# A change to a kernel

A Trainium2 kernel in Tile. Each change is traced through the code before it is run; then its result is given, and at the end why.

## The inputs

From the reference program:

~~~python
D_MODEL = 1024
BATCH = 1
SEQ = 256
DEPTH = 2
MIX_WIDTH = D_MODEL
M_HEADS = 4
M_HEAD_DIM = (MIX_WIDTH // 2) // M_HEADS
M_WIDTH = M_HEADS * M_HEAD_DIM
A_HEADS = 8
A_HEAD_DIM = (MIX_WIDTH - M_WIDTH) // A_HEADS
A_WIDTH = A_HEADS * A_HEAD_DIM
D_FF = 4 * D_MODEL
CONV_WIDTH = 5
M_CHUNK = 64
DILATED_PATTERNS = ((128, 1), (512, 4), (2048, 16))
BAND_BLOCK = 64
ROPE_THETA = 10000.0
NORM_EPS = 1e-6
NEG_INF = -1e30
IN_SPLITS = (M_WIDTH, M_WIDTH, M_WIDTH, M_WIDTH, 2 * M_HEADS, 2 * M_HEADS, A_WIDTH, A_WIDTH, A_WIDTH)
IN_WIDTH = 4 * M_WIDTH + 4 * M_HEADS + 3 * A_WIDTH
N_MIXERS = 2
POOL_WINDOWS = (2, 4, 8, 16)
POOL_GROUPS = len(POOL_WINDOWS)
POOL_GROUP_DIM = D_MODEL // POOL_GROUPS
N_HEADS = 16
N_KV_GROUPS = 4
HEADS_PER_GROUP = N_HEADS // N_KV_GROUPS
HEAD_DIM = D_MODEL // N_HEADS
Q_DIM = N_HEADS * HEAD_DIM
KV_DIM = N_KV_GROUPS * HEAD_DIM
N_BRANCHES = 3
IN_PROJ_DIM = Q_DIM + 2 * N_BRANCHES * KV_DIM + N_BRANCHES * N_HEADS
CMP_STRIDE = 16
def setup_inputs(seed=0):
    out = dict(first_inputs(seed))
    for name, value in second_inputs(seed + 1).items():
        if name != "x":
            out[name + "_2"] = value
    return out
def setup_inputs(seed=0):
    import zlib
    import numpy as np
    out = dict(_drawn_inputs(seed))
    spreads = {}
    factors = {'gate_i_b': 8.0,
     'head_norm_g': 3.848,
     'nsa_pe_k_2': 8.0,
     'nsa_w1_k_2': 3.085,
     'nsa_w2_k_2': 3.171,
     'nsa_pe_v_2': 3.909}
    for name, (base, spread) in spreads.items():
        noise = np.random.default_rng([zlib.crc32(name.encode()), seed]).standard_normal(out[name].shape)
        drawn = base * np.exp(spread * noise) if base else spread * noise
        out[name] = __import__('jax').numpy.asarray(drawn.astype(out[name].dtype))
    for name, factor in factors.items():
        out[name] = (out[name] * factor).astype(out[name].dtype)
    return out
~~~

## The kernel

This version passes the check below. Parts that the changes do not touch are left out, as marked.

~~~python
import math
from contextlib import ExitStack
import numpy as np
import concourse.bass as bass
import concourse.tile as tile
from concourse import mybir
from concourse.bass import ds
F32 = mybir.dt.float32
F32R = mybir.dt.float32r
BF16 = mybir.dt.bfloat16
I32 = mybir.dt.int32
AF = mybir.ActivationFunctionType
# ... lines 13 to 15 left out
KT = D // 128
# ... lines 17 to 41 left out
def _consts():
# ... lines 43 to 64 left out
    for g, w in enumerate(POOL_W):
# ... lines 66 to 101 left out
def wload(K, src, kt, n, cut=1):
# ... lines 103 to 109 left out
    K.line = [last] if K.line else []
    return v
def wsplit(K, v, kt, n, perm=None, cut=1):
# ... lines 113 to 116 left out
    for d, (h, l) in [(v[:, q], (hi[:, q], lo[:, q])) for q in part] if perm is None else [
# ... lines 118 to 120 left out
        with behind(K, list(K.hold) + K.hold_at.pop(K.loads - 1, [])):
            nc.scalar.activation(h, d, AF.Copy)
            K.lo.tensor_tensor(l, d, h.bitcast(F32), op=OP.subtract)
    return hi, lo
def behind(K, hold=None):
# ... lines 126 to 135 left out
class W:
    def __init__(self, K, src, kt, n, perm=None, per=None, cut=1):
# ... lines 138 to 140 left out
        for k0 in range(0, kt, per):
            q = min(per, kt - k0)
            self.parts.append(wsplit(K, wload(K, src[:, k0:k0 + q, :], q, n, cut), q, n, perm, cut))
# ... lines 144 to 146 left out
class Packed:
    def __init__(self, ap, per, k0=0, k1=None, n=slice(None)):
        self.ap, self.per, self.k0, self.n = ap, per, k0, n
    def __getitem__(self, at):
        _, k, n = at
        n = self.n if n == slice(None) else n
        b, o = divmod(self.k0 + k.start, self.per)
        q = k.stop - k.start
        if o + q > self.per:
            return Packed(self.ap, self.per, self.k0 + k.start, None, n)
# ... lines 157 to 160 left out
    nc.tensor.matmul(ps, l[0], r[0], start=start, stop=False)
    nc.tensor.matmul(ps, l[0], r[1], start=False, stop=False)
    nc.tensor.matmul(ps, l[1], r[0], start=False, stop=stop)
def bank(K, tag):
    return K.ps.tile([128, 512], F32, name=tag, tag=tag, bufs=K.banks[tag])
def any_bank(K):
    K.flip = not K.flip
    return bank(K, "mm" if K.flip else "mx")
def evac_hl(K, dst_hi, dst_lo, ps):
    return (K.nc.scalar.activation(dst_hi, ps, AF.Copy),
            K.nc.vector.tensor_tensor(dst_lo, ps, dst_hi.bitcast(F32), op=OP.subtract))
def transpose_hl(K, xT, src, t, nk, k0=0):
    for q in range(0, nk, 4):
        n = min(4, nk - q)
        ps = any_bank(K).rearrange("p (a b) -> p a b", a=4)
        for j in range(n):
            K.nc.tensor.transpose(ps[:, j, :], src[:, (q + j) * 128:(q + j + 1) * 128], K.ident)
        last = evac_hl(K, xT[:, k0 + q:k0 + q + n, 0, t * 128:(t + 1) * 128],
                       xT[:, k0 + q:k0 + q + n, 1, t * 128:(t + 1) * 128], ps[:, :n, :])
# ... lines 180 to 183 left out
def row_bc(K, pool, src, n, name=None, tag=None, tile=None):
# ... lines 185 to 188 left out
def rms_factor(K, x, fill=None):
# ... lines 190 to 195 left out
        K.last = [nc.scalar.activation(junk, x[:, h * 512:(h + 1) * 512], AF.Square, accum_out=ss[:, h:h + 1])]
# ... lines 197 to 205 left out
def layer_norm(K, pool, x, g, b, out, fill=None, done=None, hold=()):
# ... lines 207 to 209 left out
    with K.tc.high_priority():
# ... lines 211 to 219 left out
        for h in range(2):
            o = slice(h * 512, (h + 1) * 512)
            last = nc.vector.scalar_tensor_tensor(out[:, o], out[:, o], mv[:, 3:4], b[:, o], op0=OP.mult, op1=OP.add)
            if done is not None:
                done(h)
    return last
def out_rows(K, wo, yT, k0, nk, x, scale=None, ws=None, tiles=(0, 1)):
    ws = ws or [W(K, wo[:, q:q + 2, :], 2, 1024) for q in range(k0, k0 + nk, 2)]
    for t in tiles:
        for h in range(2):
            ps = bank(K, "mm")
            for n, w in enumerate(ws):
                gemm_tm(K, ps, w, h * 512, 512, yT, t, nk=2, k0=k0 + 2 * n, first=n == 0, last=n == len(ws) - 1)
# ... lines 233 to 252 left out
def gemm_cm(K, ps, w, c0, m, xT, nk=KT):
    for k in range(nk):
        mm3(K.nc, ps, w(k, c0, c0 + m), chan(xT, k), k == 0, k == nk - 1)
def gemm_tm(K, ps, w, c0, n, xT, t, nk=KT, k0=0, first=True, last=True):
    for k in range(nk):
        mm3(K.nc, ps, tok(xT, k0 + k, t), w(k, c0, c0 + n), first and k == 0, last and k == nk - 1)
# ... lines 259 to 261 left out
        K.nc.vector.scalar_tensor_tensor(o, o, scale, acc[t][h], op0=OP.mult, op1=OP.add)
# ... lines 263 to 265 left out
def down_chunk(K, acc, w, hT, nk, first, last, tiles=(0, 1)):
# ... lines 267 to 269 left out
def rope_cm(K, pool, ps, cos, sin, perm, out, name="rp", scale=1.0, tag="mm"):
    nc = K.nc
    n = ps.shape[1]
    if tag is None:
        sw = pool.tile([128, n], F32, name=name + "r", tag=name + "r", bufs=2)
        for q in range(4):
            nc.scalar.activation(sw[32 * q:32 * q + 32], ps[32 * (q ^ 1):32 * (q ^ 1) + 32], AF.Copy, scale=scale)
        nc.vector.scalar_tensor_tensor(out, ps, scale, cos, op0=OP.mult, op1=OP.mult)
# ... lines 278 to 281 left out
    nc.scalar.activation(raw, ps, AF.Copy, scale=scale)
# ... lines 283 to 293 left out
def dilated_half(K, pool, cst, qT, kT, v, yT, hq):
# ... lines 295 to 299 left out
    for hh in range(4):
        h = hq * 4 + hh
        pb = 64 * (h % 2)
        ps = bank(K, "acc")
# ... lines 304 to 316 left out
        else:
            nc.scalar.activation(pT, pt, AF.Copy)
# ... lines 319 to 327 left out
def rows_T(K, yT, src, nk, k0, tiles=(0, 1)):
    ps = bank(K, "mx")[:, :nk * 256].rearrange("p (k i) -> p k i", k=nk)
# ... lines 330 to 333 left out
    evac_hl(K, yT[:, k0:k0 + nk, 0, c], yT[:, k0:k0 + nk, 1, c], ps[:, :, c])
def conv_silu(K, pool, ps, taps, out):
    nc = K.nc
    y = pool.tile([128, 256], F32, name="cy", tag="rpr", bufs=2)
    nc.scalar.activation(out, ps, AF.Copy)
    nc.scalar.activation(y, out, AF.Copy, scale=taps(2))
# ... lines 340 to 347 left out
def gate_rows(K, pool, cst, gT, S):
    nc = K.nc
    ps = bank(K, "acc").rearrange("p (a b) -> p a b", a=2)
# ... lines 351 to 358 left out
    R = lambda q: gm if q == M else (ga if q < 4 else gb)[:36, q % 4, :]
    nc.gpsimd.memset(R(FC), 0.0)
    nc.gpsimd.memset(gm, 0.0)
    nc.vector.tensor_copy(R(LI), ps[:36, 0, :])
    nc.vector.tensor_copy(R(TMP2), ps[:36, 1, :])
    nc.scalar.activation(R(TMP), R(TMP2), AF.Abs)
    nc.scalar.activation(R(TMP), R(TMP), AF.Exp, scale=-1.0)
    nc.scalar.activation(R(TMP), R(TMP), AF.Ln, bias=1.0)
    nc.vector.tensor_scalar(R(LF), R(TMP2), 0.0, None, op0=OP.min)
    nc.vector.tensor_tensor(R(LF), R(LF), R(TMP), op=OP.subtract)
    for d in range(2):
        s = slice(32 * d, 32 * d + 4)
        v = (lambda a: a[s]) if d == 0 else (lambda a: a[s][:, ::-1])
        nc.vector.tensor_tensor_scan(v(R(FC)), v(one), v(R(LF)), 0.0, op0=OP.mult, op1=OP.add)
    nc.vector.tensor_tensor(R(G), R(LI), R(FC), op=OP.subtract)
    for d in range(2):
        s = slice(32 * d, 32 * d + 4)
        v = (lambda a: a[s]) if d == 0 else (lambda a: a[s][:, ::-1])
        nc.vector.tensor_tensor_scan(v(R(M)), v(one), v(R(G)), -BIG, op0=OP.mult, op1=OP.max)
    nc.vector.tensor_tensor(R(TMP), R(FC), R(M), op=OP.add)
    nc.scalar.activation(R(EN), R(TMP), AF.Exp, scale=-1.0)
    nc.vector.tensor_scalar(R(EN), R(EN), math.sqrt(128.0), None, op0=OP.mult)
    nc.vector.tensor_scalar(gm, gm, -1.0, None, op0=OP.mult)
    pt = bank(K, "acc")[:, :144].rearrange("p (q t c) -> p q t c", q=2, t=2)
    for q, src in enumerate((G, EN)):
        for t in range(2):
            nc.tensor.transpose(pt[:, q, t, :], R(src)[:, t * 128:(t + 1) * 128], K.ident[:36, :36])
    col = pool.tile([128, 2, 2, 36], F32, name="gcol", bufs=1)
    nc.vector.tensor_copy(col, pt)
    S.col, S.M = col, R(M)
def mlstm_head(K, pool, cst, qT, kT, v1, gs, S, yT, h):
# ... lines 390 to 415 left out
    for t in range(2):
# ... lines 417 to 429 left out
        nc.scalar.activation(o, po[:, 0, 0:128], AF.Copy, scale=dn[:, 0:1])
# ... lines 431 to 441 left out
def hybrid_layer(K, x, L, A, cst, prm, n2g, gbias, rs, wv, late, pool2, ahead):
    nc = K.nc
    w_in = rows_kt(A["w_in"][L])
    with ExitStack() as es:
# ... lines 446 to 452 left out
        def proj_tm(c, each):
            w = W(K, w_in[:, :, c:c + 512], KT, 512)
            for t in range(2):
                ps = bank(K, "mm")
# ... lines 457 to 459 left out
        for t in range(2):
            rms_scale(K, x[:, t, :], rs[t], g1, xn[:, t, :])
            K.hold = transpose_hl(K, xT, xn[:, t, :], t, KT)
            ps = bank(K, "mm")
            gemm_tm(K, ps, wv, 0, 512, xT, t)
            nc.scalar.activation(v1[:, t, :, 0:128], ps.rearrange("p (h d) -> p h d", h=4), AF.Copy)
# ... lines 466 to 468 left out
        ps = bank(K, "mm")[:16, :256]
        gemm_cm(K, ps, wg, 0, 16, xT)
        gT = pool.tile([16, 256], F32, name="gT")
        nc.scalar.activation(gT, ps, AF.Identity, bias=gbias[:, L:L + 1])
        S = Ctx()
        gate_rows(K, pool, cst, gT, S)
        K.hold = []
# ... lines 476 to 482 left out
        def mlstm_qk(n):
            w = W(K, w_in[:, :, n * 512:(n + 1) * 512], KT, 512) if n else wq
            for b in range(4):
                ps = bank(K, "mm")[:, :256]
# ... lines 487 to 494 left out
        def attn_qk(n, hq):
            c = (2064, 2576)[n] + hq * 256
            w = W(K, w_in[:, :, c:c + 256], KT, 256)
            for b in range(2):
                ps = bank(K, "mm")[:, :256]
                gemm_cm(K, ps, w, b * 128, 128, xT)
                rope_cm(K, pool, ps, cst("cos"), cst("sin"), cst("perm"), qk[n][:, hq * 2 + b, :],
                        scale=-0.125 if n == 0 else 1.0, tag=None if n else "mm")
# ... lines 503 to 509 left out
        proj_tm(3088, lambda t, ps: nc.scalar.activation(av[:, t, :], ps, AF.Copy))
# ... lines 511 to 524 left out
    for q in range(4):
        ps = bank(K, "acc").rearrange("p (k i) -> p k i", k=2)
# ... lines 527 to 530 left out
        for j in range(2):
            k = 2 * q + j
            g = n2g[:, L * 8 + k:L * 8 + k + 1]
            K.hold = [nc.scalar.activation(xT[:, k, 0, :], ps[:, j, :], AF.Copy, scale=g),
# ... lines 535 to 545 left out
        K.hold = K.hold if f == 0 else []
# ... lines 547 to 566 left out
    ahead = ahead(pool)
# ... lines 568 to 573 left out
    return rs, ahead
def pool_ahead(K, A, pool):
    nc = K.nc
    P = Ctx()
# ... lines 578 to 582 left out
    P.w = wsplit(K, raw, KT, 256)
    P.fg = row_bc(K, pool, A["final_g"], D, "fg")
    pc = pool.tile([128, C2.shape[1]], F32, name="poolc")
    nc.sync.dma_start(pc, A["c2"])
    P.amat = pc.rearrange("p (s g t) -> p s g t", s=2, g=4)
    P.g = row_bc(K, pool, A["ln_g_2"][0, 0], D, "lng")
    P.b = row_bc(K, pool, A["ln_b_2"][0, 0], D, "lnb")
    return P
def pool_mix(K, x, rs, P, pool):
    nc = K.nc
    (hi, lo), fg, amat, g, b = P.w, P.fg, P.amat, P.g, P.b
# ... lines 594 to 598 left out
    ps = [any_bank(K).rearrange("p (q t) -> p q t", q=2) for _ in range(4)]
# ... lines 600 to 604 left out
    K.hold = []
# ... lines 606 to 627 left out
        K.lo = nc.gpsimd
        for c, K.hold in zip((0, FF2), hold):
            w.append(W(K, wg[:, :, c:c + 256], KT, 256))
        K.lo = nc.vector
# ... lines 632 to 675 left out
        K.hold = []
# ... lines 677 to 682 left out
def causal_group(K, pool, diag, q, k, v, po, tiles):
# ... lines 684 to 686 left out
    for i in range(4):
        ps = pt = bank(K, "acc")
# ... lines 689 to 700 left out
        else:
            nc.scalar.activation(pT[:, c0:c1], pt[:, c0:c1], AF.Copy)
# ... lines 703 to 707 left out
def gated(K, pool, yg, po, r, first, tiles=(0, 1)):
# ... lines 709 to 711 left out
        K.nc.vector.tensor_tensor(yg, po, bc(r, 64), op=OP.mult)
        return
    tmp = pool.tile([128, 2, 4, 64], F32, name="ntmp", bufs=2)[:, s]
    K.nc.vector.tensor_tensor(tmp, po, bc(r, 64), op=OP.mult)
    K.nc.vector.tensor_tensor(yg, yg, tmp, op=OP.add)
def compressed_pair(K, pool, cst, qT, gp, kcb, vcb, gcol, yg, first):
    nc = K.nc
    ps = bank(K, "acc").rearrange("p (t a i n) -> p t a i n", t=2, a=2, i=4)
# ... lines 720 to 740 left out
    nc.scalar.activation(pcT, pt, AF.Copy)
# ... lines 742 to 748 left out
def nsa_layer(K, x, A, route):
    nc = K.nc
    with ExitStack() as es:
# ... lines 752 to 764 left out
        hold, K.hold = K.hold, []
# ... lines 766 to 768 left out
        def value(n, t):
            ps = bank(K, "mm")[:, :256]
            gemm_tm(K, ps, wkv[n], 256, 256, xT, t)
            nc.scalar.activation(vv[n][:, t].rearrange("p g d -> p (g d)"), ps, AF.Copy)
# ... lines 773 to 779 left out
        def keys(n):
            for b in range(2):
                ps = bank(K, "mm")[:, :256]
                gemm_cm(K, ps, wkv[n], b * 128, 128, xT)
                rope_cm(K, pool, ps, cos, sin, perm, kT[n][:, b, :], tag="mx")
        def gates():
            w = W(K, w_in[:, :, 2560:2608], KT, 48)
            ps = bank(K, "mm")[:48, :256]
# ... lines 788 to 794 left out
        def queries(gp):
            w = W(K, w_in[:, :, gp * 512:(gp + 1) * 512], KT, 512,
                  perm=lambda o: o.rearrange("p (i a d) -> p a i d", a=2, d=64))
            for i in range(4):
                ps = bank(K, "mm")[:, :256]
# ... lines 800 to 802 left out
        def hidden(n):
# ... lines 804 to 808 left out
            for q in range(2):
                ps = bank(K, "mm")[:, :256]
                gemm_cm(K, ps, w, n * 256 + q * 128, 128, xT)
                nc.scalar.activation(rb[:, q, :], ps, AF.Copy)
            blk = pool.tile([128, 16, 4, 15], F32, name="blk", bufs=1)
            for g in range(4):
                pd = bank(K, "mm")[:, :256]
# ... lines 816 to 824 left out
            ph = bank(K, "mm")[:, :60]
# ... lines 826 to 835 left out
        def compressed():
# ... lines 837 to 841 left out
            pk = bank(K, "mm")[:, :60]
# ... lines 843 to 849 left out
            for g in range(4):
                pv = bank(K, "mm")[:15, :64]
# ... lines 852 to 854 left out
        def causal(g, yg, first, tiles=(0, 1), branches=(0, 1)):
# ... lines 856 to 873 left out
        K.hold = []
# ... lines 875 to 896 left out
        S = Route(K, A) if route else None
# ... lines 898 to 904 left out
        self.tile, self.at = tile, 0
# ... lines 906 to 913 left out
class Route:
    def __init__(self, K, A):
        nc = K.nc
        self.K, self.off, n = K, {}, C4.shape[1]
# ... lines 918 to 921 left out
        K.line = [nc.sync.dma_start(self.w, A["router"])]
        self.cst = lambda q: ct[:O4[q][1], O4[q][0]:O4[q][0] + O4[q][2]]
        onsu = K.xp.tile([128, 256], F32R, name="onsu", tag="junk")
        self.on, self.su = onsu[:, :128], onsu[:, 128:]
        nc.scalar.activation(self.on, self.cst("su"), AF.Identity, scale=0.0, bias=1.0)
        nc.scalar.activation(self.su, self.cst("su"), AF.Copy)
# ... lines 928 to 930 left out
    def choose(self, x, t):
        K, nc, sc, w, xT, lg, rk, Q = self.K, self.K.nc, self.sc, self.w, self.xT, self.lg, self.rk, self.Q
        for q in range(2):
# ... lines 934 to 938 left out
            nc.scalar.activation(o, ps, AF.Copy)
        ps = bank(K, "acc")[:, :8]
# ... lines 941 to 959 left out
        K, nc, Q, m = self.K, self.K.nc, self.Q, self.msk
# ... lines 961 to 971 left out
def route_order(K, pool, S):
# ... lines 973 to 1003 left out
    R = wide(pool, 48, 192 + 64, name="R").rearrange("p (a b) -> p a b", a=6)
    for q in range(6):
        nc.vector.tensor_tensor(gt, ge, Q[:, q:q + 1, :].to_broadcast([128, 8, 8]), op=OP.mult)
        nc.vector.tensor_reduce(R[:, q, :], gt, axis=AX.X, op=OP.add)
    ri = pool.tile([1, 17], I32, name="ri")
    nc.vector.tensor_copy(ri[:, 0:16], R[0:1, 0:2, :].rearrange("p a b -> p (a b)"))
    ov = sc(9)[0:1]
    nc.vector.tensor_tensor(ov[:, 0:8], R[0:1, 1, :], cst("lim")[0:1, :], op=OP.is_gt)
    nc.vector.tensor_reduce(ov[:, 8:9], ov[:, 0:8], axis=AX.X, op=OP.max)
    nc.vector.tensor_copy(ri[:, 16:17], ov[:, 8:9])
    cw = pool.tile([128, 8, 2, 2], F32R, name="cw")
    for t in range(2):
        nc.vector.tensor_copy(cw[:, :, t, 0], R[:, 4 + t, :])
        nc.vector.tensor_tensor(cw[:, :, t, 1], R[:, 4 + t, :], cw[:, :, t, 0].bitcast(F32), op=OP.subtract)
    return R, ri, cw
class Tile:
    def __init__(self, s0, kind):
# ... lines 1021 to 1023 left out
        self.xg, self.P, self.sb, self.sg, self.hT = None, None, False, {}, {}
    def take(self, o):
        self.xg, self.PT, self.cs = o.xg, o.PT, o.cs
def buffer(K, pool, name, i, shape, dt, bufs):
    b = K.boxes.get(name)
    return b[i % len(b)] if b else pool.tile(shape, dt, name=name, bufs=bufs)
def select(K, pool, R, p, tl, tiles=(0, 1)):
    nc = K.nc
    if tl.P is None:
        tl.P = pool.tile([128, 2, 128], F32, name="P", bufs=2)
        tl.Pr = pool.tile([128, 2, 128], F32R, name="Pr", bufs=2)
    m = tl.m
    src = K.iota[:, None, :m].to_broadcast([128, 128 // m, m])
    for t in tiles:
        K.last = nc.vector.tensor_scalar(tl.P[:, t, :].rearrange("p (a b) -> p a b", b=m), src, float(tl.s0),
                                R[:, 2 + t, p:p + 1], op0=OP.add, op1=OP.is_equal)
    if 1 in tiles:
        K.last = nc.vector.tensor_copy(tl.Pr, tl.P)
def gather(K, pool, x, R, cw, p, tl, n):
    gather_x(K, pool, x, R, p, tl, n)
    gather_w(K, pool, cw, p, tl, n)
def gather_x(K, pool, x, R, p, tl, n, between=None):
# ... lines 1046 to 1049 left out
    xg = buffer(K, pool, f"xg{n}", 0, *([[128, KT, m], F32] if tl.full else [[128, KT, m // 64, 128], F32R]), dbl)
    if between is None:
        if tl.P is None:
            select(K, pool, R, p, tl)
        steps = [(k, t) for k in range(KT) for t in range(2)]
    else:
        select(K, pool, R, p, tl, [0])
        K.hold_at[K.loads + 2] = [K.last]
        steps = [(k, t) for t in range(2) for k in range(KT)]
    ps = {}
    hold = []
    for k, t in steps:
        if between is not None and (k, t) == (4, 0):
            hold = [between()]
            select(K, pool, R, p, tl, [1])
        if t == 0 and k % 4 == 0:
            ps[k] = bank(K, "mm")[:, :4 * m].rearrange("p (a b) -> p a b", a=4)
        k0 = k - k % 4
        with behind(K, hold):
            nc.tensor.matmul(ps[k0][:, k % 4, :], x[:, t, k * 128:(k + 1) * 128], tl.P[:, t, :m],
# ... lines 1070 to 1073 left out
        if tl.full:
            nc.scalar.activation(xg[:, k0:k0 + 4, :], ps[k0], AF.Copy)
        elif half:
            evac_hl(K, xg[:, k0:k0 + 4, 0, 0:64], xg[:, k0:k0 + 4, 0, 64:128], ps[k0])
        else:
            evac_hl(K, xg[:, k0:k0 + 4, 0, :], xg[:, k0:k0 + 4, 1, :], ps[k0])
    tl.xg = xg
def gather_w(K, pool, cw, p, tl, n):
    nc = K.nc
    dbl = 2 if n == 0 else 1
    Pr = tl.Pr
    pp = bank(K, "mm")
    for t in range(2):
        nc.tensor.matmul(pp[:, t * 128:(t + 1) * 128], Pr[:, t, :], K.identr, start=True, stop=True)
    for t in range(2):
        nc.tensor.matmul(pp[:, 256:258], Pr[:, t, :], cw[:, p, t, :], start=t == 0, stop=t == 1)
    tl.PT = pool.tile([128, 256], F32R, name=f"PT{n}", bufs=dbl)
    K.flip8 = (K.flip8 + 1) % 8
    tl.cs = K.cs[:, K.flip8:K.flip8 + 1]
    nc.scalar.activation(tl.PT, pp[:, 0:256], AF.Copy)
    nc.vector.tensor_reduce(tl.cs, pp[:, 256:258], axis=AX.X, op=OP.add)
# ... lines 1095 to 1103 left out
def fold(K, pool, a, ps, m=64):
    K.nc.scalar.activation(a, ps[64:128, :], AF.Copy)
    K.nc.vector.tensor_tensor(a, ps[0:64, :], a, op=OP.add)
    if m == 32:
        b = pool.tile([32, 512], F32, name="fq")
        K.nc.scalar.activation(b, a[32:64], AF.Copy)
# ... lines 1110 to 1113 left out
        self.p, self.tiles = p, [Tile(*t) for t in tiles]
        self.static = 0 if p == 0 else None
        self.full = self.tiles[0].full
def run_experts(K, pool, A, x, R, ri, cw, y, experts, hook=None, last=False):
    nc = K.nc
    NF = FE // 512
    def begin(E):
# ... lines 1121 to 1126 left out
        E.gu = [Packed(gu[c], 4) for c in range(2 * NF)]
        E.dn = Packed(A["moe_dn"][ds(e, 1)].rearrange("o b p (k n) -> (o b) p k n", k=2), 2)
        for n, tl in enumerate(E.tiles):
            tl.n, tl.g = (f"l{E.p}", "l") if tl.full else (n, n)
        enter(E, 0)
    def enter(E, n):
        if E.tiles[n].xg is None:
            gather(K, pool, x, R, cw, E.p, E.tiles[n], E.tiles[n].n)
    def up1(E, f):
        w = (Raw if E.full else W)(K, E.gu[f], KT, 512)
        for tl in E.tiles:
            ps = bank(K, "mm")
            for k in range(KT):
                if tl.full:
                    G = 128 // tl.m
                    prod_full(K, tl, ps, k % G, tl.xg[:, k], w(k, 0, 512), k < G, k >= KT - G)
                else:
                    prod(K, tl, ps, tl.xg[:, k], w(k, 0, 512), k == 0, k == KT - 1)
# ... lines 1145 to 1147 left out
    def up2(E, f):
        w = (Raw if E.full else W)(K, E.gu[NF + f], KT, 512)
        for tl in E.tiles:
            ps = bank(K, "mm")
            for k in range(KT):
                if tl.full:
                    G = 128 // tl.m
                    prod_full(K, tl, ps, k % G, tl.xg[:, k], w(k, 0, 512), k < G, k >= KT - G)
                else:
                    prod(K, tl, ps, tl.xg[:, k], w(k, 0, 512), k == 0, k == KT - 1)
# ... lines 1158 to 1160 left out
    def mid(E, f):
        for tl in E.tiles:
# ... lines 1163 to 1166 left out
            pt = bank(K, "mm")[:, :4 * m].rearrange("p (a b) -> p a b", a=4)
# ... lines 1168 to 1176 left out
    def down(E, f):
        w = (Raw if E.full else W)(K, E.dn[:, f * 4:f * 4 + 4, :], 4, 1024)
        for tl in E.tiles:
# ... lines 1180 to 1191 left out
            if tl.sb:
                if f == 0:
                    a = buffer(K, pool, "sacc", 0, [128, D], F32, 1)
                    tl.acc = [a[:, 0:512], a[:, 512:1024]]
                for h in range(2):
                    ps = bank(K, "mm")
# ... lines 1198 to 1211 left out
        tl, = E.tiles
# ... lines 1213 to 1217 left out
            combine(tl, [h])
    def weigh(tl, halves=(0, 1)):
        if K.weighed is not None and K.weighed[0] is not tl:
            K.weighed[1]()
        K.weighed = tl, lambda: combine(tl, halves)
        a, b = K.ye
        for h in halves:
            o = slice(h * 512, (h + 1) * 512)
            nc.scalar.activation(a[:, o], tl.acc[h], AF.Copy, scale=tl.cs)
            nc.vector.scalar_tensor_tensor(b[:, o], tl.acc[h], tl.cs, a[:, o].bitcast(F32),
                                           op0=OP.mult, op1=OP.subtract)
        tl.y = a, b
    def combine(tl, halves=(0, 1)):
        if K.weighed is None or K.weighed[0] is not tl:
            return
        K.weighed = None
        a, b = tl.y
        for t in range(2):
            for h in halves:
                o = slice(h * 512, (h + 1) * 512)
                ps = bank(K, "mm")
                nc.tensor.matmul(ps, tl.PT[:, t * 128:(t + 1) * 128], a[:, o], start=True, stop=False)
                nc.tensor.matmul(ps, tl.PT[:, t * 128:(t + 1) * 128], b[:, o], start=False, stop=True)
                nc.vector.tensor_tensor(y[:, t, o], ps, y[:, t, o], op=OP.add)
    def settle():
        if late:
            combine(late.pop(0))
        if late:
            weigh(late[0])
    steps = [(E, f) for E in experts for f in range(NF)]
    late, begun = [], set()
    N = len(steps)
    for i in range(N + 2):
        for E, f in steps[i:i + 3]:
            if id(E) not in begun:
                begun.add(id(E))
                begin(E)
        if i < N:
            E, f = steps[i]
            if f == 0:
                for n in range(1, len(E.tiles)):
                    enter(E, n)
            up1(E, f)
            yield E, f
        if hook is not None:
            hook(i)
        if 1 <= i <= N:
            mid(*steps[i - 1])
        settle()
        if i < N:
            up2(E, f)
            yield E, f
        if i >= 2:
            E, f = steps[i - 2]
            if last and i == N + 1:
                finish(E, f)
                break
            down(E, f)
            if f == NF - 1:
                while late:
                    settle()
                late = list(E.tiles)
                weigh(late[0])
            yield E, f
    while late:
        settle()
def moe_layer(K, x, A, out, ps1, S):
    nc = K.nc
    with ExitStack() as es:
        pool = es.enter_context(K.tc.tile_pool(name="moe", reuse_waits="tile", bufs=1))
        K.cs, K.flip8 = pool.tile([128, 8], F32, name="cs"), 0
        K.identr = pool.tile([128, 128], F32R, name="identr")
        K.iota = pool.tile([128, 128], F32, name="iota")
        F0, F1 = (0, "f"), (128, "f")
        H = lambda s0: (s0, "h")
        NF = FE // 512
        with K.tc.tile_pool(name="exp", reuse_waits="tile", bufs=1) as ep:
            ps1.close()
            K.ps = es.enter_context(K.tc.tile_pool(name="psx", reuse_waits="tile", bufs=1,
                                                   space=bass.MemoryType.PSUM))
# ... lines 1298 to 1304 stand in the diff
            E = [Expert(p, t) for p, t in enumerate(([F0], [F0, H(128)], [F0], [F0], [F0], [(0, "s")], [(0, "q")], [(0, "q")]))]
            gather_x(K, ep, x, S.Q, 0, E[0].tiles[0], 0, lambda: S.place(1))
            K.hold_at[K.loads + 3] = [K.last]
            R, ri, cw = route_order(K, pool, S)
            nc.vector.tensor_copy(K.identr, K.ident)
            gather_w(K, ep, cw, 0, E[0].tiles[0], 0)
            y = K.xTp.tile([128, 2, D], F32, name="y", tag="xT0")
            ye = K.xTp.tile([128, 2, D], F32R, name="ye", tag="xT1")
            K.ye, K.weighed = (ye[:, 0], ye[:, 1]), None
            for t in range(2):
# ... lines 1315 to 1330 stand in the diff
                    p, n = ahead[i - 3]
# ... lines 1332 to 1341 stand in the diff
                    done += 1
            for _ in light:
                pass
            over = nc.values_load(ri[0:1, 16:17], min_val=0, max_val=1)
            with K.tc.If(over > 0):
                K.line = []
                rest = ((0, F1), (1, H(192)), (2, F1), (3, H(128)), (5, H(64)), (6, H(32)), (7, H(32)))
                for _ in go([Expert(p, [t]) for p, t in rest]):
                    pass
        with K.tc.tile_pool(name="fin", reuse_waits="tile", bufs=1) as fp:
            g = row_bc(K, fp, A["ln_g_2"][1, 1], D, "lng")
            b = row_bc(K, fp, A["ln_b_2"][1, 1], D, "lnb")
            o = fp.tile([128, 2, D], F32, name="o")
            hold = []
            for t in range(2):
                def store(h):
                    c = slice(h * 512, (h + 1) * 512)
                    nc.sync.dma_start(out[0, t * 128:(t + 1) * 128, c], o[:, t, c])
                hold = [layer_norm(K, fp, y[:, t, :], g, b, o[:, t, :], None, store, hold)]
def build(tc, A, out, stage=None):
    nc = tc.nc
    K = Ctx()
    K.lo = nc.vector
    K.tc, K.nc, K.hold, K.hold_at, K.spare, K.loads, K.line, K.boxes = tc, nc, [], {}, {}, 0, [], {}
    with ExitStack() as es:
        K.cons = es.enter_context(tc.tile_pool(name="cons", reuse_waits="tile", bufs=1))
        K.xp = es.enter_context(tc.tile_pool(name="xp", reuse_waits="tile", bufs=1))
        K.raw = es.enter_context(tc.tile_pool(name="raw", reuse_waits="tile", bufs=5))
        K.hl = es.enter_context(tc.tile_pool(name="hl", reuse_waits="tile", bufs=4))
        dense = es.enter_context(ExitStack())
        K.xTp = dense.enter_context(tc.tile_pool(name="xT", reuse_waits="tile", bufs=1))
        K.banks, K.flip = {"mm": 2, "mx": 2, "acc": 4}, False
        K.ident = K.cons.tile([128, 128], F32, name="ident")
        nc.scalar.dma_start(K.ident, A["ident"])
        half = K.cons.tile([128, 4], F32, name="mhalf")
        K.mhalf = half[:, 0:1]
        nc.vector.memset(K.mhalf, -0.5)
        nc.scalar.activation(half[:, 1:2], K.mhalf, AF.Square)
        ps1 = es.enter_context(ExitStack())
        K.ps = ps1.enter_context(tc.tile_pool(name="ps", reuse_waits="tile", bufs=4, space=bass.MemoryType.PSUM))
        x = K.xp.tile([128, 2, D], F32, name="x", tag="x")
        for t in range(2):
            with tc.high_priority():
                nc.sync.dma_start(x[:, t, :], A["x"][0, t * 128:(t + 1) * 128, :])
        if stage in (None, "hyb", "pool"):
            rs = [rms_factor(K, x[:, t, :]) for t in range(2)]
        with ExitStack() as ms:
            mlp = lambda: ms.enter_context(tc.tile_pool(name="mlp", reuse_waits="tile", bufs=1))
            if stage in (None, "hyb"):
                cp = ms.enter_context(tc.tile_pool(name="c1", reuse_waits="tile", bufs=1))
                ct = cp.tile([128, C1.shape[1]], F32, name="c1")
                cst = lambda n: (sel if n in O0 else ct)[:(O0 | O1)[n][1], (O0 | O1)[n][0]:(O0 | O1)[n][0] + (O0 | O1)[n][2]]
                prm = K.cons.tile([128, 80], F32, name="prm")
                sel = K.cons.tile([128, 72], F32, name="sel")
                n2g = K.cons.tile([128, 16], F32, name="n2g")
                gb = half[:16, 2:4]
                def consts():
                    nc.sync.dma_start(gb, A["gate_b"])
                    nc.sync.dma_start(prm, A["conv"])
                    nc.sync.dma_start(sel, A["c0"])
                    nc.sync.dma_start(ct, A["c1"])
                    nc.sync.dma_start(n2g, A["n2g"])
                    nc.vector.tensor_scalar(prm, prm, 0.5, None, op0=OP.mult)
                with ExitStack() as m0:
                    rs, wv = hybrid_layer(K, x, 0, A, cst, prm, n2g, gb, rs, None, consts,
                                          lambda: m0.enter_context(tc.tile_pool(name="mlp0", reuse_waits="tile", bufs=1)),
                                          lambda pool: first_weights(K, A, 1) if stage is None else None)
                if stage is None:
                    pools = []
                    mlp1 = lambda: pools.append(mlp()) or pools[0]
                    rs, ahead = hybrid_layer(K, x, 1, A, cst, prm, n2g, gb, rs, wv, lambda: None, mlp1,
                                             lambda pool: pool_ahead(K, A, pool))
                    scaled = pool_mix(K, x, rs, ahead, pools[0])
            elif stage == "pool":
                pool = mlp()
                scaled = pool_mix(K, x, rs, pool_ahead(K, A, pool), pool)
        if stage in (None, "pool"):
            ffn_layer(K, x, A, scaled)
        S = None
        if stage in (None, "nsa"):
            x, S = nsa_layer(K, x, A, stage is None)
        if stage in (None, "moe"):
            if S is None:
                S = Route(K, A)
# ... lines 1426 to 1448 left out
def kernel(**inputs):
# ... lines 1450 to 1453 left out
    for name, a in arrays_of(inputs).items():
# ... lines 1455 to 1461 left out
~~~

## The check

Each version is built for the chip and then run in the instruction-level simulator with its race detector on. The run must end, and the outputs must be finite and agree with the reference within bounds. A version can fail by a data race, a semaphore race, a deadlock, NaN or inf, wrong values, a read of memory that it has not written, or a refusal by the build. The simulator fills memory that was never written with NaN and refuses most reads of bytes that still belong to an earlier tile. Tile gives a tile its slot at its first write; tiles of one tag take their slots in the order in which the code first writes them, while other ready work may be reordered; a deadlock over slots is found when the kernel is built.

## Change 1, to the kernel above

~~~diff
--- before.py
+++ after.py
@@ -1298,7 +1298,7 @@
             K.banks = {"mm": 4, "acc": 4}
             spare = [("xg0", 2), ("more", 1), ("box0", 1), ("box1", 1), ("box2", 1)]
             for q in range(44):
-                for n in range(q > 0, 5 if q < 2 else 2):
+                for n in range(q > 0, (5, 4)[q] if q < 2 else 2):
                     K.spare[K.loads + 7 + 9 * q + n] = lambda n=n: ep.tile(
                         [128, 2048], F32, name=f"spare{n}", tag=spare[n][0], bufs=spare[n][1])
             nc.vector.tensor_copy(K.iota, S.cst("iota"))
@@ -1315,16 +1315,35 @@
                 nc.vector.tensor_scalar(y[:, t, :], x[:, t, :], ALPHA, None, op0=OP.mult)
             go = lambda *a: run_experts(K, ep, A, x, R, ri, cw, y, *a)
             E[1].tiles[1].sb = True
-            ahead = [(1, 0), (1, 1), (5, 0), (6, 0), (7, 0)]
+            ahead = [(1, 0), (1, 1)]
+            slots = {6: 0, 7: 32, 5: 64}
+            def few():
+                b = ep.tile([128, 2048], F32, name="box2", tag="box2")
+                xg = b[:, 0:1024].rearrange("p (k m) -> p k m", m=128)
+                K.boxes["sgl"] = [b[:, c:c + 512] for c in (1024, 1536)]
+                P = ep.tile([128, 2, 128], F32, name="P", bufs=2)
+                for p, c in slots.items():
+                    tl = E[p].tiles[0]
+                    select(K, ep, R, p, tl)
+                    for t in range(2):
+                        nc.vector.tensor_copy(P[:, t, c:c + tl.m], tl.P[:, t, :tl.m])
+                    gather_w(K, ep, cw, p, tl, f"l{p}")
+                    tl.xg = xg[:, :, c:c + tl.m]
+                for k0 in range(0, KT, 4):
+                    ps = bank(K, "mm").rearrange("p (a b) -> p a b", a=4)
+                    for k in range(k0, k0 + 4):
+                        for t in range(2):
+                            nc.tensor.matmul(ps[:, k % 4, :], x[:, t, k * 128:(k + 1) * 128], P[:, t, :],
+                                             start=t == 0, stop=t == 1)
+                    nc.scalar.activation(xg[:, k0:k0 + 4, :], ps, AF.Copy)
             def boxes():
-                b = [ep.tile([128, 2048], t, name=f"box{n}", tag=f"box{n}") for n, t in enumerate((F32R, F32, F32))]
-                g = [b[1][:, c:c + 512] for c in range(0, 2048, 512)]
+                b = [ep.tile([128, 2048], t, name=f"box{n}", tag=f"box{n}") for n, t in enumerate((F32R, F32))]
                 K.boxes["xg1"] = [b[0][:, 0:1024].rearrange("p (k o m) -> p k o m", o=1, m=128)]
                 K.boxes["hT1"] = [b[0][:, c:c + 512].rearrange("p (k o m) -> p k o m", o=1, m=128) for c in (1024, 1536)]
-                K.boxes["sg1"], K.boxes["sgl"], K.boxes["sacc"] = g[0:2], g[2:4], [b[2][:, 0:1024]]
-                for p, c, m in ((5, 1024, 64), (6, 1536, 32), (7, 1792, 32)):
-                    K.boxes[f"xgl{p}"] = [b[2][:, c:c + KT * m].rearrange("p (k m) -> p k m", m=m)]
+                K.boxes["sg1"], K.boxes["sacc"] = [b[1][:, c:c + 512] for c in (0, 512)], [b[1][:, 1024:2048]]
             def hook(i):
+                if i == 2:
+                    few()
                 if i == 4:
                     boxes()
                 if 3 <= i < len(ahead) + 3:
@@ -1332,10 +1351,10 @@
                     select(K, ep, R, p, E[p].tiles[n])
                 if 4 <= i < len(ahead) + 4:
                     p, n = ahead[i - 4]
-                    gather(K, ep, x, R, cw, p, E[p].tiles[n], f"l{p}" if p > 1 else n)
-            light, done, due = go([E[5], E[6], E[7]]), 0, 0.0
-            rate = (0.4, 1.35, 0.45, 0.45, 0.45)
-            for q, (e, f) in enumerate(go([E[q] for q in (0, 1, 2, 3, 4)], hook, True)):
+                    gather(K, ep, x, R, cw, p, E[p].tiles[n], n)
+            light, done, due = go([E[6], E[7], E[5]]), 0, 0.0
+            rate = (0.4, 1.4, 0.48, 0.48, 0.48)
+            for e, f in go([E[q] for q in (0, 1, 2, 3, 4)], hook, True):
                 if E[5].tiles[0].xg is not None:
                     due += rate[e.p]
                 while done < int(due) and next(light, None):
~~~

### Trace

1. The diff, hunk by hunk.
- `(5, 4)[q]`: the spare landing tiles of round q = 1 lose n = 4, tag `box2`. Round q = 0 keeps n = 0..4.
- `ahead` shrinks to `(1, 0), (1, 1)`. New `few()` takes a `box2` tile [128, 2048], a tile `P` with bufs=2, per-expert selects, three `gather_w` calls, two `mm` banks, and 32 matmuls.
- `boxes()` loses `box2`. `sacc` moves to `box1` columns 1024..2047, and `sgl` moves to `box2` columns 1024..2047.
- `hook(2)` calls `few()`. The light order becomes 6, 7, 5, the rates change, and the name argument of `gather` changes.

2. Spare keys. Let B be `K.loads` when the loop runs. Key B + 7 + 9q + n is set.
- q = 0: `(5, 4)[0]` = 5, so keys B+7..B+11 carry tags xg0, more, box0, box1, box2.
- q = 1: range(1, 4) gives B+17, B+18, B+19 with more, box0, box1. The old B+20 (box2) is gone.
- q = 2 gives B+26 (more), and q = 43 gives B+395 (more).
So one `box2` landing tile remains, at B+11. Does that load come before or after `few()`?

3. Loads per call. A spare tile holds 2048 floats per partition. `up1` and `up2` take KT * 512 = 4096 floats, and the operand is `Packed(gu[c], 4)`, four k of 512 = 2048. `down` takes 4 * 1024 = 4096 with `Packed(..., 2)`, two k of 1024 = 2048. Each call therefore makes two loads, and a full step makes six. The line that chooses `per` is left out, but a load of 4096 would not fit the [128, 2048] spare, and the packed blocks hold 2048.

4. The passing version tests that count. The loads are i=0: 0-3; i=1: 4-7; i=2: up1 8, 9, up2 10, 11, down 12, 13; i=3: up1 14, 15, up2 16, 17, down 18, 19; i=4: up1 20, 21, then `hook(4)` and `boxes()`. The old final `box2` landing key, 20, falls in the up1 immediately before `boxes()` took `box2` for long use. Light loads did not start earlier, because `E[5].tiles[0].xg` was set at hook(6). The count agrees with the old constants.

5. Could other loads lie between B and `up1(0)`? `gather_x`, `route_order` and `gather_w` make no load in their printed lines. `S.place(1)` is partly left out, yet step 4 shows the keys work with no such offset. The lookup line of `wload` is also left out. Counting before or after its increment makes key 11 the load 11 or load 10, and both belong to up2 of i=2.

6. Order at i=2. The body runs `up1(E, f)` (loads 8, 9), `yield`, `hook(2)` and hence `few()`, `mid`, `settle`, then `up2(E, f)` (loads 10, 11). The yield after up1 cannot start light work, because `E[5].tiles[0].xg` is still None. So `few()` writes its `box2` tile first, through `nc.scalar.activation(xg[:, k0:k0 + 4, :], ps, AF.Copy)`. The spare `box2` tile receives its DMA after it. The tag has bufs=1 in both places.

7. When is the tile of `few()` free? `tl.xg = xg[:, :, c:c + tl.m]` makes it the gathered input of experts 6, 7 and 5. `up1` and `up2` of those experts read `tl.xg[:, k]` for every f. `K.boxes["sgl"]` is a slice of the same tile. Its release depends on all accessors, the last ones in expert 5, which is now last in the light list.

8. Can the light experts finish without load 11? The load fills half of the weights of up2 at i=2. Until it lands, its `wsplit` cannot write its hi/lo tiles, and later tiles of the `hl` ring are first written behind them. Main loads such as down(0) and up1 of i=3 are issued behind load 11, each load behind the one before it (`K.line`). Each light load interleaved with the main ones comes behind them. Light proceeds at the rate of 0.4 per main yield, so expert 5 lies many main steps later. Reordering of ready work does not help, since the order of issue binds the loads.
The cycle: load 11 waits for the release of the tile of `few()`; the release waits for expert 5; expert 5 waits for its own loads, which are issued behind load 11.

9. `P` tiles, bufs=2. First writes run: P of expert 6, the shared P (by the `tensor_copy`), P of 7, P of 5. The per-expert P is read by its copies and by the `tl.Pr` copy, so it is released quickly. The slots come from a free pool, so P of 7 and P of 5 can reuse the short-lived slot while the shared one stays. No cycle is established here.

10. Coverage of the shared P: expert 6 columns 0..31, expert 7 columns 32..63, expert 5 columns 64..127. All 128 are written for t = 0, 1 before the matmuls. `tl.m` of 32, 32 and 64 matches the old (5, 64), (6, 32), (7, 32) table. Each xg row is 8 * 128 = 1024 floats, so it ends where `sgl` starts. This closes.

11. Legality. The matmuls have fp32 operands x and P as in `gather_x`, with a 512-column output equal to one 2 KiB bank. Groups open and close one at a time (`start=t == 0`, `stop=t == 1`), so the Trainium skill's PSUM page hazard, two groups open at once in one bank and quadrant, does not arise. ScalarE reads the PSUM bank and writes SBUF.

12. `box0` and `box1`. `boxes()` stays at i=4. Light loads now begin after i=2, which only moves keys 18 and 19 earlier relative to `boxes()`. `sacc` at 1024..2047 and `sg1` at 0..1023 do not overlap. This closes.

13. `gather_w(..., f"l{p}")` yields the same `PTl6`-style names, and `begin` later sets `tl.n` to the same string while `enter` skips a filled xg. `K.flip8` advances once per gather, and its columns remain eight. Nothing adverse is shown.

14. Weighing. The values and shapes of `few()` hold. The remaining `box2` landing tile at key B+11 follows the long-lived `box2` tile of `few()` with one slot, and the experts that must release that slot depend on weights queued behind that load. The order comes from code, not from timing, so it should be met on every schedule, at build. The residual doubt lies in the unprinted lines of `wload`. The forecast is a deadlock over slots.

Verdict before the run: it deadlocks (chance of passing: 17 in 100).

### Result

The version deadlocked.

~~~text
DeadlockException: Deadlock detected!
Tile spare4_10108 (needed by I-10109, InstDMACopy from kernel.py::109) is waiting for a slot of tag 'box2' of pool 'exp' (bufs=1); all of that tag's slots are held by box2_10027.
Tile P_12173 (needed by I-12175, InstTensorScalarPtr from kernel.py::1038) is waiting for a slot of tag 'P' (without tag= or offset=, a tile's tag is its name) of pool 'exp' (bufs=2); all of that tag's slots are held by P_10245, P_10393.
If the tiles on a line above must be live at the same time, raise bufs= for their tag or give some of them another tag.
  line 1477, in kernel: with tile.TileContext(nc, schedule_with_timeline_sim=True) as tc:
~~~

## Trying a fix

Steps 6 and 8 found this. `spare4_10108` is the round-zero landing tile at key B+11; `box2_10027`, the tile of `few()`, holds its one slot. `P_12173` appears to queue behind that stall. The spare `box2` landing must go, keeping `few()` at hook 2.

~~~diff
--- before.py
+++ after.py
@@ -1299,5 +1299,5 @@
             spare = [("xg0", 2), ("more", 1), ("box0", 1), ("box1", 1), ("box2", 1)]
             for q in range(44):
-                for n in range(q > 0, (5, 4)[q] if q < 2 else 2):
+                for n in range(q > 0, 4 if q < 2 else 2):
                     K.spare[K.loads + 7 + 9 * q + n] = lambda n=n: ep.tile(
                         [128, 2048], F32, name=f"spare{n}", tag=spare[n][0], bufs=spare[n][1])
~~~

Round zero now stops at `box1`, so `few()` is the only taker of `box2` and no load waits for it. Load B+11 should land in the `raw` ring, which frees slots by splits in load order. No space is added. The P wait should vanish with the stalled work. Remaining risks are the earlier light experts against the `raw`, `hl` and `mm` rings, a dependence in an unprinted line, or a wrong value that the deadlock hid. Chance of passing: 77 in 100.

The patched version passed the check.

The pass confirms that the `box2` landing tile was the fault and that the deadlock hid no other the check sees; the patched version was not run on a chip. The patch cures the fault and gives up one landing tile, with whatever overlap it gave. "must go" is too strong: a landing at a load before `few()` could stay. That load B+11 now lands in `raw` rests on left-out lines. That `raw` "frees slots by splits in load order" is too wide: `(Raw if E.full else W)` sends the loads of experts 5, 6 and 7 to `Raw`, not to the splits of `W`, and the body of `Raw` is left out. The `box2` entry of `spare` is unused.

## Why change 1 failed

The rule that decides the case: a one-slot tag serves its tiles in the order in which the code first writes them, and the later tile waits until the last use of the earlier one is done. If any use of the earlier tile depends on the later tile, no schedule exists. The rule comes from the message and from Tile's slots. Before the change, `boxes()` at `i == 4` took `box2` for long use after the last landing load of that tag, key B+20.

On a chip. The build stops while the instructions are being ordered, so no program exists and nothing reaches a chip.

The trace in hindsight. Steps 6 to 8 decided it, with the loads counted in 3 to 5. Step 1's "32 matmuls" is false: KT is 8 and t takes two values, so 16. Step 11's "with a 512-column output" is false: each matmul writes `ps[:, k % 4, :]`, 128 columns, and four such outputs share the bank. Step 8's "Light proceeds at the rate of 0.4 per main yield" holds for expert 0 only; the rate is 1.4 in expert 1 and 0.48 afterwards. The wait on `box2` stands without it. The failing run settles step 5's doubt about the offset far enough: the load comes after `few()`. Steps 3, 5 and 8 leaned on unprinted lines of `wload` and `W`; the hi/lo chain in 8 was inferred. Step 9 found no cycle among the `P` tiles, and step 12 none on `box0` and `box1`; the patched version leaves both as they were and passes.

To carry over. When the first write of a tile moves within its tag, list the tiles of that tag in the order of their first writes. Check that, where a later tile must wait for the slot of an earlier one, no use of the earlier tile depends on the later one, directly or through anything else, such as another tag or the order of issue.
